# A change to a kernel

A Trainium2 kernel in Tile. Each change is traced through the code before it is run; then its result is given, and at the end why.

## The inputs

From the reference program:

~~~python
D_MODEL = 2048
BATCH = 1
SEQ = 512
DEPTH = 1
GRID_W = 64
MIX_DIM = D_MODEL
CONV_DIM = MIX_DIM // 2
NA_HEADS = 16
NA_HEAD_DIM = 64
NA_DIM = NA_HEADS * NA_HEAD_DIM
CONV_K = 31
WIN_H = 8
WIN_W = 16
IN_COLS = 2 * CONV_DIM + 3 * NA_DIM
D_FF = 5632
FFN_K = 3
EPS = 1e-6
kernel_name = "hybrid_conformer_conv_natten_convffn"
_drawn_inputs = setup_inputs
def setup_inputs(seed: int = 0) -> dict:
    key = jax.random.key(seed)
    ks = jax.random.split(key, 18)
    L = DEPTH
    def nrm(k, shape, scale):
        return jax.random.normal(k, shape, jnp.float32) * scale
    return {
        "x": nrm(ks[0], (BATCH, SEQ, D_MODEL), 1.0),
        "attn_norm_g": 1.0 + nrm(ks[1], (L, D_MODEL), 0.02),
        "w_in": nrm(ks[2], (L, D_MODEL, IN_COLS), D_MODEL ** -0.5),
        "conv_dw_w": nrm(ks[3], (L, CONV_K, CONV_DIM), CONV_K ** -0.5),
        "conv_dw_b": nrm(ks[4], (L, CONV_DIM), 0.02),
        "conv_ln_g": 1.0 + nrm(ks[5], (L, CONV_DIM), 0.02),
        "conv_ln_b": nrm(ks[6], (L, CONV_DIM), 0.02),
        "rpb": nrm(ks[7], (L, NA_HEADS, 2 * WIN_H - 1, 2 * WIN_W - 1), 0.1),
        "conv_out_g": 1.0 + nrm(ks[8], (L, CONV_DIM), 0.02),
        "na_out_g": 1.0 + nrm(ks[9], (L, NA_DIM), 0.02),
        "w_out": nrm(ks[10], (L, MIX_DIM, D_MODEL), MIX_DIM ** -0.5),
        "ffn_norm_g": 1.0 + nrm(ks[11], (L, D_MODEL), 0.02),
        "w_up": nrm(ks[12], (L, D_MODEL, 2 * D_FF), D_MODEL ** -0.5),
        "ffn_dw_w": nrm(ks[13], (L, FFN_K, 2 * D_FF), FFN_K ** -0.5),
        "ffn_dw_b": nrm(ks[14], (L, 2 * D_FF), 0.02),
        "w_down": nrm(ks[15], (L, D_FF, D_MODEL), D_FF ** -0.5),
        "final_norm_g": 1.0 + nrm(ks[16], (D_MODEL,), 0.02),
    }
def setup_inputs(seed=0):
    import zlib
    import numpy as np
    out = dict(_drawn_inputs(seed))
    spreads = {}
    factors = {'conv_dw_b': 2.711,
     'conv_ln_g': 4.234,
     'conv_ln_b': 4.912,
     'conv_out_g': 5.575,
     'na_out_g': 5.259,
     'ffn_norm_g': 5.03,
     'ffn_dw_b': 5.051,
     'final_norm_g': 2.902}
    for name, (base, spread) in spreads.items():
        noise = np.random.default_rng([zlib.crc32(name.encode()), seed]).standard_normal(out[name].shape)
        drawn = base * np.exp(spread * noise) if base else spread * noise
        out[name] = __import__('jax').numpy.asarray(drawn.astype(out[name].dtype))
    for name, factor in factors.items():
        out[name] = (out[name] * factor).astype(out[name].dtype)
    return out
~~~

## The kernel

This version passes the check below.

~~~python
from contextlib import ExitStack, contextmanager, nullcontext
import numpy as np
import concourse.bass as bass
import concourse.tile as tile
from concourse import mybir
from concourse.masks import make_identity
from concourse._compat import with_exitstack
F32 = mybir.dt.float32
F32R = mybir.dt.float32r
AF = mybir.ActivationFunctionType
ALU = mybir.AluOpType
AX = mybir.AxisListType
P = 128
D = 2048
S = 512
GW = 64
CONV = 1024
HEADS = 16
DH = 64
NA = 1024
CK = 31
WH = 8
WW = 16
FF = 5632
EPS = 1e-6
KD = D // P
NC_ = CONV // P
NP_ = HEADS // 2
NF = FF // P
U = 8
PAD = CK // 2
BLK = 16
NB = GW // BLK
HG = 8
KEYS = ((0, 0), (1, 0), (1, 1), (0, 2))
WITHIN = ((0, 1, 2, 3), (1, 0, 3, 2))
H = S // 2
NK = NF // 2
KEEP = 4
NT = 75
NR = 9
AHEAD = 3
FAR = 8
NW = 4
WARM = 11
SOONER = 100
TAPS = 4
NEG = -1.0e30
TURN = (3, 2, 4, 5, 1, 0, 6)
FIRST = (3, 2, 5, 0)
TURN2 = (3, 0, 4, 1, 2, 6, 5)
Q = D // 2 // S
TAIL = 4
ROW = 2048
ORDER = "aaaqqaqaaaqqaqqq"
NORM_AT = 5
LATER = (5, 6)
RA_AFTER = 5
PCOLS = [("g1", KD), ("dww", NC_ * CK), ("dwb", NC_), ("lng", NC_), ("lnb", NC_), ("cog", NC_),
         ("nag", NC_), ("g2", KD), ("fww", 2 * NF * 3), ("fwb", 2 * NF)]
POFF = {}
_o = 0
for _n, _w in PCOLS:
    POFF[_n] = _o
    _o += _w
NPAR = _o
@with_exitstack
def layer(ctx: ExitStack, tc: tile.TileContext, xT, xn, w_0, w_in, w_out, w_up, w_down, par, tab, g3, out):
    nc = tc.nc
    consts = ctx.enter_context(tc.tile_pool(name="consts", bufs=1))
    wpool = ctx.enter_context(tc.tile_pool(name="w", bufs=3))
    tp = ctx.enter_context(tc.tile_pool(name="t", bufs=NT))
    sm = ctx.enter_context(tc.tile_pool(name="sm", bufs=2))
    dram = ctx.enter_context(tc.tile_pool(name="dram", bufs=1, space=bass.MemoryType.DRAM))
    psm = ctx.enter_context(tc.tile_pool(name="psm", bufs=3, space=bass.MemoryType.PSUM))
    psa = ctx.enter_context(tc.tile_pool(name="psa", bufs=1, space=bass.MemoryType.PSUM))
    @contextmanager
    def shifted(by):
        at = tc.cur_priority
        tc.cur_priority = max(at + by, 0)
        yield
        tc.cur_priority = at + (tc.cur_priority - max(at + by, 0))
    def t2(name, dt=F32):
        return tp.tile([P, S], dt, tag="t2k", name=name)
    def t4(shape, name):
        return wpool.tile(shape, F32, tag="raw", name=name, bufs=NR)
    prm = consts.tile([P, NPAR], F32, name="prm")
    g1 = consts.tile([P, KD], F32, name="g1")
    nc.scalar.dma_start(g1, par[:, :KD])
    cuts = (0, 1, 2, 4, 8, 12, 16)
    first = []
    for k0, k1 in zip(cuts[:3], cuts[1:4]):
        first.append(t2("we")[:, :2 * (k1 - k0) * P])
        nc.scalar.dma_start(first[-1], w_0[:, 2 * k0 * P:2 * k1 * P])
    def pc(name, i):
        o = POFF[name] + i
        return prm[:, o:o + 1]
    ones_r = consts.tile([P, P], F32R, name="ones")
    ones = ones_r.bitcast(F32)
    nc.vector.memset(ones, 1.0)
    idle = t2("idle")
    nc.scalar.activation(idle[:, :1], ones[:, :1], AF.Sqrt)
    ps = psm.tile([P, S], F32, tag="mm", name="warm")
    for _ in range(WARM):
        nc.tensor.matmul(ps[:, :P], ones, ones, start=True, stop=True)
    ident = consts.tile([P, P], F32, name="ident")
    make_identity(nc, ident)
    def raw_unit(src, n):
        raw = t4([P, U * P], "raw")
        return raw, nc.sync.dma_start(raw[:, :n], src)
    def parts(raw, n):
        hi = wpool.tile([P, U * P], F32R, tag="whi", name="whi", bufs=NW)
        lo = wpool.tile([P, U * P], F32R, tag="wlo", name="wlo", bufs=NW)
        with tc.issue_after(copies.pop().ins) if copies else nullcontext():
            i = nc.scalar.activation(hi[:, :n], raw[:, :n], AF.Copy)
        j = nc.vector.tensor_sub(lo[:, :n], raw[:, :n], hi[:, :n].bitcast(F32))
        with tc.issue_after(j.ins), shifted(600):
            for _ in range(min(len(taps), TAPS)):
                taps.pop(0)()
        return hi, lo, i, j
    def unit(src, n):
        return parts(raw_unit(src, n)[0], n)[:2]
    tight, taps, copies = [], [], []
    def group(ps, ws, ms, first, last):
        for k, ((hi, _, wk), (mh, ml)) in enumerate(zip(ws, ms)):
            hi = hi[:, wk * P:(wk + 1) * P]
            nc.tensor.matmul(ps, hi, mh, start=first and k == 0, stop=False)
            nc.tensor.matmul(ps, hi, ml, start=False, stop=False)
        for k, ((_, lo, wk), (mh, _)) in enumerate(zip(ws, ms)):
            i = nc.tensor.matmul(ps, lo[:, wk * P:(wk + 1) * P], mh, start=False, stop=last and k == len(ws) - 1)
        return i
    steps, asteps = [], []
    def tick(behind):
        for todo in (steps, asteps):
            while todo:
                try:
                    with tc.issue_after(behind.ins):
                        next(todo[0])
                    break
                except StopIteration:
                    todo.pop(0)
    plan, made = [], []
    def weights():
        at = weights.at
        weights.at += 1
        for i in range(at, min(at + 1 + FAR, len(plan))):
            if i in sums:
                sums.pop(i)()
        while len(made) < min(at + 1 + AHEAD, len(plan)):
            made.append(plan[len(made)]())
        return made[at]
    weights.at = 0
    sums = {}
    A11, A12, A21, A22 = range(4)
    wsum = {c: [dram.tile([P, U * P], F32, name=f"ws{c}_{k}") for k in range(NK)] for c in (1, 2, 4, 6)}
    jobs = [(c, k) for c in (1, 4, 2, 6) for k in range(NK)]
    open_job = []
    def behind(i, ins):
        tc.add_manual_dep(i.ins, ins.ins.name,
                          mybir.DependencyInfo(mybir.DependencyClass.Sync, mybir.DependencyReason.DATA),
                          reason="behind")
    def sum_ahead(ins):
        job = jobs.pop(0) if jobs else None
        if job:
            c, k = job
            a = {1: w_down[k, A22], 2: w_down[k, A21], 4: wsum[1][k], 6: wsum[4][k]}[c]
            behind(nc.gpsimd.dma_start(wsum[c][k], a), ins)
        if open_job:
            c, k = open_job.pop()
            nc.gpsimd.dma_start(wsum[c][k], w_down[k, {1: A21, 2: A11, 4: A11, 6: A12}[c]], accum_op=ALU.add,
                                max_dma_last_dim=ROW)
        if job:
            open_job.append(job)
    def split(src, g, name):
        h, l = t2(name + "h", F32R), t2(name + "l", F32R)
        nc.scalar.activation(h, src, AF.Copy, scale=g)
        nc.vector.scalar_tensor_tensor(l, src, g, h.bitcast(F32), op0=ALU.mult, op1=ALU.subtract)
        return h, l
    def sum_sq(acc, src, first, to=slice(0, S)):
        if first:
            nc.scalar.activation(acc, src, AF.Square)
        else:
            q = t2("sq")[:, to]
            nc.scalar.activation(q, src, AF.Square)
            nc.vector.tensor_add(acc, acc, q)
    def stat():
        if where:
            return psa.tile([P, S], F32, tag="tr", name="st", bufs=2)
        return psa.tile([P, 2, S], F32, tag="sc", name="st")[:, 0]
    where = []
    def root_steps(sums, n, name, bank=None):
        v, r, y = (sm.tile([P, S // P], F32, tag="rs" + c, name="rs" + c) for c in "vry")
        h = sm.tile([P, S // P], F32R, tag="rsh", name="rsh")
        nc.vector.tensor_scalar(v, sums, 1.0 / n, EPS, op0=ALU.mult, op1=ALU.add)
        nc.scalar.activation(r, v, AF.Sqrt)
        nc.vector.tensor_mul(y, r, r)
        nc.vector.tensor_add(y, y, v)
        nc.vector.reciprocal(y, y)
        nc.vector.scalar_tensor_tensor(y, y, 2.0, r, op0=ALU.mult, op1=ALU.mult)
        nc.vector.tensor_copy(h, y)
        nc.vector.tensor_sub(v, y, h.bitcast(F32))
        dg = [t2("dg", F32R) for _ in range(2)]
        for d, x in zip(dg, (h.bitcast(F32), v)):
            for i in range(S // P):
                nc.vector.tensor_scalar(d[:, i * P:(i + 1) * P], ident, x[:, i:i + 1], None, op0=ALU.mult)
        yield
        ps = bank() if bank else stat()
        for i in range(2):
            nc.tensor.matmul(ps, ones_r, dg[i], start=i == 0, stop=i == 1)
        res = t2(name)
        nc.scalar.activation(res, ps, AF.Copy)
        return res
    def rsqrt_steps(acc, n, name, bank=None):
        ps = stat()
        for i in range(S // P):
            nc.tensor.matmul(ps[:, i:i + 1], acc[:, i * P:(i + 1) * P], ones[:, 0:1], start=True, stop=True)
        return (yield from root_steps(ps[:, :S // P], n, name, bank))
    xs, x1 = [], []
    pin = tc.keep_in_program_order
    def split_x(k, x):
        h, l = t2("xh", F32R), t2("xl", F32R)
        pin(nc.scalar.activation(h, x, AF.Copy, scale=g1[:, k:k + 1]))
        pin(nc.vector.scalar_tensor_tensor(l, x, g1[:, k:k + 1], h.bitcast(F32), op0=ALU.mult, op1=ALU.subtract))
        xs.append((h, l))
    def piece(raw, k0, k1):
        if k1 - k0 > 2:
            raw, i = raw_unit(w_0[:, 2 * k0 * P:2 * k1 * P], 2 * (k1 - k0) * P)
            pin(i)
            w = parts(raw, 2 * (k1 - k0) * P)
        else:
            w = t2("weh", F32R)[:, :2 * (k1 - k0) * P], t2("wel", F32R)[:, :2 * (k1 - k0) * P]
            w += nc.scalar.activation(w[0], raw, AF.Copy), nc.vector.tensor_sub(w[1], raw, w[0].bitcast(F32))
        pin(w[2])
        pin(w[3])
        return k0, k1, w[0], w[1]
    pieces, early = [], []
    for k in range(2):
        x = t2("x")
        pin(nc.sync.dma_start(x, xT[0][:, k * S:(k + 1) * S]))
        split_x(k, x)
        pieces.append(piece(first[k], k, k + 1))
    for p, at in ((1, 2), (2, 3), (3, 0), (4, 4), (5, 0), (6, 5), (7, 0)):
        x = t4([P, 2 * S], "x")
        pin(nc.sync.dma_start(x, xT[p]))
        for k in range(2):
            split_x(2 * p + k, x[:, k * S:(k + 1) * S])
        if at:
            pieces.append(piece(first[2] if at == 2 else None, cuts[at], cuts[at + 1]))
    squares = sm.tile([P, S // P, 2], F32, tag="ss", name="ss")
    for u in range(2):
        raw, i = raw_unit(w_in[NC_ + 1, :, u * U * P:(u + 1) * U * P], U * P)
        pin(i)
        for t in range(2 * u, 2 * u + 2):
            for i in range(2):
                x = t4([P, D // 2], "xn")
                pin(nc.sync.dma_start(x, xn[t * P:(t + 1) * P, i * D // 2:(i + 1) * D // 2]))
                if t == 2 * u and i == 0:
                    w = parts(raw, U * P)
                    pin(w[2])
                    pin(w[3])
                    early.append(w[:2])
                pin(nc.scalar.activation(x, x, AF.Square, accum_out=squares[:, t, i:i + 1]))
    last = pin(nc.sync.dma_start(prm, par))
    for i in range(6):
        plan.append(lambda i=i: early[i - 4] if i > 3 else None)
    a_, q_ = iter(range(NC_)), iter(range(NP_))
    for step in ORDER:
        i = next(a_ if step == "a" else q_)
        for n in ((NC_ + i, i) if step == "a" else (2 * NC_ + j * NP_ + i for j in range(3))):
            for u in range(KD // U):
                plan.append(lambda n=n, u=u: unit(w_in[n, :, u * U * P:(u + 1) * U * P], U * P))
    del plan[6:12]
    for half in range(2):
        for d in range(KD):
            plan.append(lambda half=half, d=d: unit(w_out[half, d], U * P))
    rstd, late = [], []
    def stats1():
        for _ in range(3):
            yield
        sums = sm.tile([P, S // P], F32, tag="s1", name="s1")
        nc.vector.tensor_reduce(sums, squares, axis=AX.X, op=ALU.add)
        rstd.append((yield from root_steps(sums, D, "rstd1")))
    steps.append(stats1())
    def project(n):
        ps = psm.tile([P, S], F32, tag="mm", name="pj")
        for u in range(KD // U):
            w = weights()
            m = group(ps, [(*w, k) for k in range(U)], xs[u * U:(u + 1) * U], u == 0, u == KD // U - 1)
            tick(m)
            if weights.at > 6 and weights.at % 2:
                sum_ahead(m)
            while late:
                late.pop()()
        return ps
    ys, ypair = [], []
    def glu(i):
        pg, pv = project(NC_ + i), project(i)
        late.append(lambda: gated(i, pg, pv))
    def first_glu():
        two = [psa.tile([P, S], F32, tag="tr", name="pj", bufs=2) for _ in range(2)]
        for n, (k0, k1, hi, lo) in enumerate(pieces):
            if n > 1:
                weights()
            for k in range(k0, k1):
                for x in range(2):
                    for i, ps in enumerate(two):
                        o = (2 * (k - k0) + i) * P
                        nc.tensor.matmul(ps, hi[:, o:o + P], xs[k][x], start=k == x == 0, stop=False)
            for k in range(k0, k1):
                for i, ps in enumerate(two):
                    o = (2 * (k - k0) + i) * P
                    m = nc.tensor.matmul(ps, lo[:, o:o + P], xs[k][0], start=False, stop=k == KD - 1)
            if n > 1:
                tick(m)
        late.append(lambda: gated(0, *two))
    def gated(i, pg, pv):
        g = t2("gate")
        nc.vector.tensor_mul(g, pg, rstd[0])
        nc.scalar.activation(g, g, AF.Sigmoid)
        nc.vector.tensor_mul(g, g, rstd[0])
        h = t2("ch")
        nc.vector.tensor_mul(h, pv, g)
        if i % 2 == 0:
            ypair.append(t4([P, 2, S], "y"))
        y = ypair[-1][:, i % 2]
        def tap(j):
            o = POFF["dww"] + i * CK + j
            a, b = max(PAD - j, 0), S + min(PAD - j, 0)
            if j == PAD:
                nc.vector.tensor_scalar(y, h, prm[:, o:o + 1], pc("dwb", i), op0=ALU.mult, op1=ALU.add)
            else:
                nc.vector.scalar_tensor_tensor(y[:, a:b], h[:, a + j - PAD:b + j - PAD], prm[:, o:o + 1], y[:, a:b],
                                               op0=ALU.mult, op1=ALU.add)
        taps.extend(lambda j=j: tap(j) for j in [PAD] + [j for j in range(CK) if j != PAD])
        ys.append(y)
    ma, ra = [], []
    def group_a():
        yield
        while taps:
            yield
        acc = t2("acc")
        nc.vector.tensor_add(acc, ys[0], ys[1])
        for i in range(2, NC_):
            nc.vector.tensor_add(acc, acc, ys[i])
        yield
        ps = psa.tile([P, 2, S], F32, tag="sc", name="st")[:, 0]
        nc.tensor.matmul(ps, ones, acc, start=True, stop=True)
        mu = t2("mu")
        nc.vector.tensor_scalar(mu, ps, 1.0 / CONV, None, op0=ALU.mult)
        acc = t2("acc")
        for i in range(NC_):
            nc.vector.tensor_sub(ys[i], ys[i], mu)
            sum_sq(acc, ys[i], i == 0)
        yield
        yield
        r = yield from rsqrt_steps(acc, CONV, "rln")
        acc = t2("acc")
        for i in range(NC_):
            nc.vector.tensor_mul(ys[i], ys[i], r)
            nc.scalar.activation(ys[i], ys[i], AF.Silu, scale=pc("lng", i), bias=pc("lnb", i))
            ma.append(split(ys[i], pc("cog", i), "ma"))
        for i in range(NC_):
            sum_sq(acc, ys[i], i == 0)
        for _ in range(RA_AFTER):
            yield
        ra.append((yield from rsqrt_steps(acc, CONV, "ra",
                                          lambda: psa.tile([P, S], F32, tag="po", name="st"))))
    mb, rb = [], []
    acc_na = t2("accna")
    def grid(t, c0, w):
        return t.rearrange("p (r c) -> p r c", c=GW)[:, :, c0:c0 + w]
    def qkv(p):
        got = []
        for j, nm in enumerate("qkv"):
            ps = project(2 * NC_ + j * NP_ + p)
            if nm == "q":
                t = t2(nm)
                by = "p (r b c) -> p r b c"
                nc.vector.tensor_mul(t.rearrange("p (b r c) -> p r b c", b=NB, r=WH),
                                     ps.rearrange(by, b=NB, r=WH), rstd[0].rearrange(by, b=NB, r=WH))
            else:
                t = t2(nm)
                by = "p (r g c) -> p r g c"
                nc.vector.tensor_mul(t.rearrange("p (g r c) -> p r g c", g=2 * NB, r=WH),
                                     ps.rearrange(by, g=2 * NB, r=WH), rstd[0].rearrange(by, g=2 * NB, r=WH))
            if nm == "k":
                ks = t2("ks")
                at = "p (n s k) -> p n s k"
                for i, by in enumerate((slice(1, NB), slice(0, NB - 1))):
                    nc.scalar.activation(ks.rearrange(at, s=2, k=DH)[:, :NB - 1, i], t.rearrange(at, s=2, k=DH)[:, by, i],
                                         AF.Copy)
                t = t, ks
            got.append(t)
        return got
    def attend(p, q, ks, v):
        hps = [slice(j * DH, (j + 1) * DH) for j in range(2)]
        vt, soft = [], []
        def turned_v():
            ps = psa.tile([P, NB, P], F32, tag="po", name="trv")
            for c in range(NB):
                m = nc.tensor.transpose(ps[:, c, :], v[:, c * P:(c + 1) * P], ident)
                if c:
                    pin(m)
            vt.extend(t2("vt").rearrange("p (c k) -> p c k", c=NB) for _ in range(2))
            nc.scalar.activation(vt[0], ps, AF.Copy)
            for hp, by in zip(hps, (slice(1, NB), slice(0, NB - 1))):
                nc.scalar.activation(vt[1][hp, :NB - 1], ps[hp, by], AF.Copy)
        def scores(b0, both, more=False):
            for i in range(2):
                b = b0 + i
                for j, hp in enumerate(hps):
                    m = nc.tensor.matmul(both[j][:, i, :], q[hp, b * P:(b + 1) * P],
                                         ks[KEYS[b][0]][hp, KEYS[b][1] * P:][:, :2 * P],
                                         start=True, stop=True)
                    if more or i or j:
                        pin(m)
        def softmax(both):
            two = tabs.pop(0)
            for j in range(2):
                tb = two[:, j]
                s = t2("s").rearrange("p (i k) -> p i k", i=2)
                nc.vector.scalar_tensor_tensor(s, both[j], DH ** -0.5, tb, op0=ALU.mult, op1=ALU.add)
                nm = sm.tile([P, 2], F32, tag="nm", name="nm")
                nc.vector.tensor_reduce(nm, s, axis=AX.X, op=ALU.max, negate=True)
                su = sm.tile([P, 2], F32, tag="su", name="su")
                for i in range(2):
                    nc.scalar.activation(s[:, i], s[:, i], AF.Exp, bias=nm[:, i:i + 1], accum_out=su[:, i:i + 1])
                nc.vector.reciprocal(su, su)
                for i in range(2):
                    nc.scalar.activation(s[:, i], s[:, i], AF.Copy, scale=su[:, i:i + 1])
                soft.append(s)
        pts = []
        def turn(two, more=False):
            for j in range(2):
                s, ps = soft.pop(0), two[j]
                for i in range(2):
                    for ch in range(2):
                        m = nc.tensor.transpose(ps[:, 2 * i + ch, :], s[:, i, ch * P:(ch + 1) * P], ident)
                        if more or i or j or ch:
                            pin(m)
        def turned_p(two):
            for ps in two:
                pt = t2("pt").rearrange("p (c k) -> p c k", c=4)
                with shifted(-SOONER):
                    i = nc.scalar.activation(pt, ps, AF.Copy)
                pts.append(pt)
            copies[:] = [i]
        def values(po, b0, more=False):
            for i in range(2):
                b = b0 + i
                for ch in range(2):
                    for j in (1, 0):
                        hp = hps[j]
                        m = nc.tensor.matmul(grid(po, b * BLK, BLK)[hp], vt[KEYS[b][0]][:, KEYS[b][1] + ch, hp],
                                             pts[b0 + j][:, 2 * i + ch, :], start=(ch == 0), stop=(ch == 1))
                        if more or (i, ch, j) != (0, 0, 1):
                            pin(m)
        tabs = []
        def table(b0):
            tb = t4([P, 2, 2, 2 * P], "tab")
            i = nc.sync.dma_start(tb, tab[2 * p:2 * p + 2, :, b0 // 2:b0 // 2 + 2].rearrange("h p k c -> p h k c"))
            if p == 0:
                pin(i)
            tabs.append(tb)
        table(0)
        table(2)
        yield
        both = psa.tile([P, 2, 2, 2 * P], F32, tag="sc", name="sc")
        both = [both[:, j] for j in range(2)]
        more = [psa.tile([P, 2, 2 * P], F32, tag="tr", name="sc", bufs=2) for _ in range(2)]
        turned_v()
        scores(0, both, True)
        scores(2, more, True)
        softmax(both)
        softmax(more)
        for _ in range(4 if p in LATER else 3):
            yield
        both = psa.tile([P, 2, 4, P], F32, tag="sc", name="trp")
        both = [both[:, j] for j in range(2)]
        more = [psa.tile([P, 4, P], F32, tag="tr", name="trp", bufs=2) for _ in range(2)]
        turn(both)
        turn(more, True)
        turned_p(both + more)
        yield
        po = psa.tile([P, S], F32, tag="po", name="po")
        values(po, 0)
        values(po, 2, True)
        ao = t2("ao")
        nc.scalar.activation(ao, po, AF.Copy)
        mb.append(split(ao, pc("nag", p), "mb"))
        sum_sq(acc_na, ao, p == 0)
        yield
    p, n = -1, 0
    for step in ORDER:
        if step == "a":
            if n < 2:
                with tc.issue_after(last.ins):
                    glu(n) if n else first_glu()
            else:
                glu(n)
            n += 1
            continue
        p += 1
        steps.append(attend(p, *qkv(p)))
        if p == NORM_AT:
            asteps.append(group_a())
    x2 = []
    for d in range(KD):
        xk = t2("x2")
        nc.sync.dma_start(xk, xT[d // 2][:, d % 2 * S:(d % 2 + 1) * S])
        x2.append(xk)
    def out_half(m, read):
        for d in range(KD):
            w = weights()
            ps = psm.tile([P, S], F32, tag="mm", name="po2")
            i = group(ps, [(*w, k) for k in range(U)], m, True, True)
            tick(i)
            if d % 3 == 0:
                sum_ahead(i)
            read(d, ps)
    wait = []
    def norm_b():
        rb.append((yield from rsqrt_steps(acc_na, NA, "rna")))
    def read_a(d, ps):
        wait.append((d, ps))
        while ra and wait:
            d, ps = wait.pop(0)
            t = t2("oa")
            nc.vector.tensor_mul(t, ps, ra[0])
            nc.vector.tensor_add(x2[d], x2[d], t)
    steps.append(norm_b())
    assert len(ma) == NC_
    out_half(ma, read_a)
    assert not steps and not asteps and not wait
    acc2 = t2("acc2")
    xt = dram.tile([S // P, P, D], F32, name="xt")
    comb = [[] for _ in range(7)]
    def halves(src, c):
        t = t2("xc", F32R)
        nc.scalar.activation(t[:, :H], src, AF.Copy)
        nc.vector.tensor_sub(t[:, H:], src, t[:, :H].bitcast(F32))
        comb[c].append(t)
    def turned(d):
        ps = psa.tile([P, S // P, P], F32, tag="tr", name="trx", bufs=2)
        for t in range(S // P):
            nc.tensor.transpose(ps[:, t, :], x2[d][:, t * P:(t + 1) * P], ident)
        r = t2("xt").rearrange("p (t k) -> p t k", t=S // P)
        nc.scalar.activation(r, ps, AF.Copy, scale=1.0 if d < KD // 2 else -1.0)
        nc.scalar.dma_start(xt[:, :, d * P:(d + 1) * P].rearrange("t p k -> p t k"), r)
    def after(d, ps):
        t = t2("oa")
        nc.vector.tensor_mul(t, ps, rb[0])
        nc.vector.tensor_add(x2[d], x2[d], t)
        t = t2("b")
        nc.scalar.activation(t, x2[d], AF.Copy, scale=pc("g2", d))
        bs[d % 2] = t[:, :H], t[:, H:]
        if d % 2 == 0:
            return
        (b11, b12), (b21, b22) = bs
        t, u = t2("t"), t2("t")
        t1, t2_, t3, t4_ = t[:, :H], t[:, H:], u[:, :H], u[:, H:]
        halves(b11, 3)
        nc.vector.tensor_sub(t3, b22, b12)
        halves(t3, 2)
        nc.vector.tensor_sub(t1, b11, b12)
        nc.vector.scalar_tensor_tensor(t2_, b22, -1.0, t1, op0=ALU.mult, op1=ALU.subtract)
        halves(t2_, 4)
        halves(b21, 5)
        halves(t1, 1)
        nc.vector.scalar_tensor_tensor(t4_, t2_, -1.0, b21, op0=ALU.mult, op1=ALU.subtract)
        halves(t4_, 0)
        halves(b22, 6)
        for i in (d - 1, d):
            sum_sq(acc2, x2[i], i == 0)
        for i in (d - 2, d - 1):
            if i >= 0:
                turned(i)
    bs = [None, None]
    rstd2 = []
    fwn = consts.tile([P, 3 * NF], F32, name="fwn")
    nc.vector.tensor_scalar(fwn, prm[:, POFF["fww"] + 3 * NF:POFF["fww"] + 6 * NF], -1.0, None, op0=ALU.mult)
    def stats2():
        rstd2.append((yield from rsqrt_steps(acc2, D, "rstd2")))
        turned(KD - 1)
    def factors(f, at):
        def load(q):
            a["q", q] = raw_unit(w_up[f, q], U * P)[0]
            return a["q", q]
        def summed(c, q1, q2):
            a[c] = raw_unit(w_up[f, q1], U * P)[0]
            nc.gpsimd.dma_start(a[c], w_up[f, q2], accum_op=ALU.add)
        def make(c):
            if c in plain and ("q", plain[c]) not in a:
                load(plain[c])
            if c in plain:
                return a["q", plain[c]]
            if c == 1:
                return a[1]
            if c == 4:
                add(a[2], a[2], load(A22))
            elif c == 6:
                add(a[2], a[2], a["q", A12])
            return a[2]
        a = {}
        plain = {0: A22, 3: A11, 5: A12}
        sums[at + TURN.index(2)] = lambda: summed(2, A21, A11)
        sums[at + TURN.index(1)] = lambda: summed(1, A22, A21)
        return [lambda c=c: parts(make(c), U * P)[:2] for c in TURN]
    add = nc.vector.tensor_add
    for f in range(NF):
        plan.extend(factors(f, len(plan)))
    order2 = [*range(NK - KEEP // 2, NK), *range(NK - KEEP // 2)]
    def unit2(c, k):
        return unit(wsum[c][k] if c in wsum else w_down[k, {0: A22, 3: A11, 5: A12}[c]], U * P)
    for c in TURN2:
        for k in order2:
            plan.append(lambda c=c, k=k: (unit2(c, k), pre.pop(0) if pre else operand(c, k)))
    out_half(mb, after)
    where.append(1)
    steps.append(stats2())
    pa = psa.tile([P, 2, S], F32, tag="sc", name="pu")[:, 0]
    pe = psa.tile([P, S], F32, tag="po", name="pu")
    pd_, pb, pc_ = (psm.tile([P, S], F32, tag="mm", name="pu") for _ in range(3))
    for x in (pe, pd_, pb):
        nc.tensor.matmul(x, comb[3][0][:, :P], comb[3][0], start=True, stop=True)
    def up(f, done):
        def product(c, ps, more):
            hi, lo = wt = weights()
            turns = [(part, n, k) for part, n in ((lo, H), (hi, S))[::-1 if c in FIRST else 1]
                     for k in range(U)]
            if f == 0 and c == 3:
                turns.sort(key=lambda a: a[2])
            for j, (part, n, k) in enumerate(turns):
                i = nc.tensor.matmul(ps[:, :n], part[:, k * P:(k + 1) * P], comb[c][k][:, :n],
                                     start=j == 0 and not more, stop=j == 2 * U - 1, skip_group_check=more)
                if j == 0 and tight:
                    pin(i)
            tick(i)
            done(TURN.index(c), i)
        def copied(to, ps):
            with shifted(-100):
                nc.scalar.activation(to, ps, AF.Copy)
        def folded(to, ps):
            nc.scalar.activation(to, ps[..., H:], AF.Copy)
            add(to, to, ps[..., :H])
        product(3, pa, False)
        tight[:] = [1] * (f > 0)
        copied(pd_, pa)
        product(2, pc_, False)
        w = t2("w")[:, :H]
        folded(w, pc_)
        product(4, pa, True)
        copied(pe, pa)
        product(5, pd_, True)
        g = t2("g")
        folded(g[:, :H], pd_)
        product(1, pa, True)
        copied(pb, pa)
        product(0, pe, True)
        v = t2("vl")
        by = v.rearrange("p (i t) -> p i t", i=2)
        folded(by[:, 1], pa)
        folded(by[:, 0], pe)
        add(by, by, w.unsqueeze(1).broadcast_to([P, 2, H]))
        product(6, pb, True)
        folded(g[:, H:], pb)
        return g, v
    def conv3(a, n):
        y = t2("uy")
        o = POFF["fww"] + 3 * n
        w, o = (prm, o) if n < NF else (fwn, o - POFF["fww"] - 3 * NF)
        nc.scalar.activation(y, a, AF.Identity, scale=w[:, o + 1:o + 2], bias=pc("fwb", n))
        nc.vector.scalar_tensor_tensor(y[:, 1:], a[:, :S - 1], w[:, o:o + 1], y[:, 1:], op0=ALU.mult, op1=ALU.add)
        nc.vector.scalar_tensor_tensor(y[:, :S - 1], a[:, 1:], w[:, o + 2:o + 3], y[:, :S - 1],
                                       op0=ALU.mult, op1=ALU.add)
        return y
    hs = [None] * NF
    hd = [dram.tile([P, S], F32, name=f"h{f}") for f in range(NF - KEEP)]
    def hidden(f, done):
        g, v = up(f, done)
        def finish():
            nc.vector.tensor_mul(g, g, rstd2[0])
            a = conv3(g, f)
            yield
            nc.vector.tensor_mul(v, v, rstd2[0])
            b = conv3(v, NF + f)
            yield
            nc.scalar.activation(a, a, AF.Silu)
            nc.vector.tensor_mul(a, a, b)
            if f < NF - KEEP:
                nc.sync.dma_start(hd[f], a)
            else:
                hs[f] = a
        if f == NF - 1:
            steps.append(finish())
        else:
            for _ in finish():
                pass
    def operand(c, k):
        if c in (3, 5, 6):
            src = hs[2 * k + (c != 3)][:, H if c == 6 else 0:][:, :H]
        else:
            (b11, b12), (b21, b22) = ((hs[i][:, :H], hs[i][:, H:]) for i in (2 * k, 2 * k + 1))
            t = t2("hc")
            src, m = t[:, :H], t[:, H:]
            if c == 2:
                nc.vector.tensor_sub(src, b22, b12)
            elif c == 1:
                nc.vector.tensor_sub(src, b11, b12)
            else:
                nc.vector.tensor_sub(m, b11, b12)
                nc.vector.scalar_tensor_tensor(src, b22, -1.0, m, op0=ALU.mult, op1=ALU.subtract)
                if c == 0:
                    nc.vector.scalar_tensor_tensor(src, src, -1.0, b21, op0=ALU.mult, op1=ALU.subtract)
        t = t2("ho", F32R)
        nc.scalar.activation(t[:, :H], src, AF.Copy)
        nc.vector.tensor_sub(t[:, H:], src, t[:, :H].bitcast(F32))
        return t
    back = [f for p in range(2) for f in range(p, NF - KEEP, 2)]
    pre = []
    def again(at, i):
        if at in (1, 3):
            pre.extend(operand(TURN2[0], k) for k in order2[len(pre):KEEP // 2 + (at > 1)])
        for _ in range(6):
            if back:
                f = back.pop(0)
                hs[f] = t2("h")
                behind(nc.gpsimd.dma_start(hs[f], hd[f]), i)
    def paced(at, i):
        if at == 3:
            sum_ahead(i)
    for f in range(NF):
        hidden(f, again if f == NF - 1 else paced)
    assert not jobs and not open_job and not back
    tight.clear()
    def four(first):
        if first:
            b = psa.tile([P, 2, S], F32, tag="sc", name="pd2")
            return [b[:, 0], b[:, 1]] + [psa.tile([P, S], F32, tag="tr", name="pd", bufs=2) for _ in range(2)]
        return [psm.tile([P, S], F32, tag="mm", name="pd") for _ in range(3)] + [psa.tile([P, S], F32, tag="po",
                                                                                         name="pd")]
    def product2(c, ps, more):
        def feed(got, banks, start, stop):
            for kind in range(3):
                for i in banks:
                    t, d = divmod(i, Q)
                    d = slice(d * S, (d + 1) * S)
                    for j, ((wh, wl), h) in enumerate(got):
                        o = H if kind == 1 else 0
                        w = wl if kind == 2 else wh
                        m = nc.tensor.matmul(ps[i], h[:, o + t * P:o + (t + 1) * P], w[:, d],
                                             start=start and not more and kind == 0 and j == 0,
                                             stop=stop and kind == 2 and j == len(got) - 1, skip_group_check=more)
            return m
        n = NK - TAIL if c == TURN2[-1] else NK
        for j in range(n):
            tick(feed([weights()], range(2 * Q), j == 0, j == NK - 1))
        if n < NK:
            got = [weights() for _ in range(NK - n)]
            assert not steps
            for i in range(2 * Q):
                feed(got, [i], False, True)
                yield i
    def rest(th, dh):
        r = []
        for i in range(2 * Q):
            t, d = divmod(i, Q)
            x = t2("xr")
            o = (Q * dh + d) * S
            nc.sync.dma_start(x, xt[2 * th + t][:, o:o + S])
            r.append(x)
        return r
    gs = []
    def factors3():
        for d in range(2 * Q):
            gs.append(t2("g3"))
            nc.sync.dma_start(gs[d], g3[:, d * S:(d + 1) * S])
            yield
        for g in gs[Q:]:
            nc.vector.tensor_scalar(g, g, -1.0, None, op0=ALU.mult)
            yield
    sq = [sm.tile([P, 2, 2 * Q], F32, tag="sq", name="sq") for _ in range(2)]
    def taken(x, ps):
        for a, b in zip(x, ps):
            add(a, a, b)
            yield
    def ready(x, ps, th, dh, only=range(2 * Q), fused=()):
        for i in only:
            t, d = divmod(i, Q)
            o = d + Q * (1 - dh)
            d += Q * dh
            add(x[i], x[i], ps[i])
            q = t2("sq")
            nc.scalar.activation(q, x[i], AF.Square, accum_out=sq[th][:, t, o:o + 1])
            if i not in fused:
                nc.vector.tensor_mul(x[i], x[i], gs[d])
            yield
    def all_but_one(th, t):
        m = sm.tile([P, 1], F32, tag="nm", name="rsm")
        nc.vector.tensor_reduce(m, sq[th][:, t, :2 * Q - 1], axis=AX.X, op=ALU.add)
        nc.vector.tensor_scalar(m, m, 1.0 / D, EPS, op0=ALU.mult, op1=ALU.add)
        return m
    def write(th, t, ys, most=None, fused=()):
        most = most or all_but_one(th, t)
        v, r, y = (sm.tile([P, 1], F32, tag="rs" + c, name="rs" + c) for c in "vry")
        last = sq[th][:, t, 2 * Q - 1:]
        nc.scalar.activation(r, last, AF.Sqrt, scale=1.0 / D, bias=most)
        nc.vector.tensor_scalar(v, last, 1.0 / D, most, op0=ALU.mult, op1=ALU.add)
        nc.vector.scalar_tensor_tensor(v, r, r, v, op0=ALU.mult, op1=ALU.add)
        nc.vector.reciprocal(v, v)
        nc.vector.tensor_scalar(y, v, r, 2.0, op0=ALU.mult, op1=ALU.mult)
        for d in reversed(range(Q)):
            for dh in range(2):
                i = t * Q + d
                x = ys[dh][i]
                if dh:
                    nc.scalar.activation(x, x, AF.Copy, scale=y)
                elif i in fused:
                    nc.vector.scalar_tensor_tensor(x, x, y, gs[d], op0=ALU.mult, op1=ALU.mult)
                else:
                    nc.vector.tensor_scalar(x, x, y, None, op0=ALU.mult)
                o = (Q * dh + d) * S
                (nc.scalar if dh else nc.sync).dma_start(out[(2 * th + t) * P:(2 * th + t + 1) * P, o:o + S], x)
                yield
    def run(c, ps, more):
        for _ in product2(c, ps, more):
            pass
    def then(*g):
        for x in g:
            yield from x
    a = four(True)
    run(3, a, False)
    e3 = rest(0, 0)
    steps.append(taken(e3, a))
    b = four(False)
    run(0, b, False)
    e0 = rest(0, 1)
    steps += [taken(e0, b), factors3()]
    run(4, a, True)
    e4 = rest(1, 0)
    steps.append(taken(e4, a))
    b = four(False)
    run(1, b, False)
    e1 = rest(1, 1)
    steps.append(taken(e1, b))
    run(2, a, True)
    steps += [ready(e0, a, 0, 1), ready(e1, a, 1, 1)]
    run(6, b, True)
    steps += [ready(e4, b, 1, 0), write(1, 0, (e4, e1)), write(1, 1, (e4, e1))]
    a = four(True)
    fused = [i for i in range(2 * Q) if i % Q == Q - 1]
    for i in product2(5, a, False):
        with shifted(-100):
            for _ in ready(e3, a, 0, 0, (i,), fused):
                pass
            if i % Q == Q - 2:
                most = all_but_one(0, i // Q)
        if i % Q == Q - 1:
            for _ in write(0, i // Q, (e3, e0), most, fused):
                pass
def _cols(a):
    return np.asarray(a).reshape(-1, P).T
def _units(w):
    k, n = w.shape
    return w.reshape(k // P, P, n // P, P).transpose(2, 1, 0, 3).reshape(n // P, P, k)
def kernel(**inputs):
    import concourse.bacc as bacc
    from concourse.bass_utils import run_bass_kernel_spmd
    a = {n: np.asarray(v) for n, v in inputs.items()}
    xT = np.ascontiguousarray(a["x"][0].T.reshape(KD // 2, 2, P, S).transpose(0, 2, 1, 3)).reshape(KD // 2, P, 2 * S)
    w_in = np.ascontiguousarray(_units(a["w_in"][0]))
    w_0 = np.ascontiguousarray(np.stack([w_in[NC_].reshape(P, KD, P), w_in[0].reshape(P, KD, P)], 2)).reshape(P, -1)
    wo = a["w_out"][0]
    w_out = np.stack([_units(wo[:CONV]), _units(wo[CONV:])])
    w_up = _units(a["w_up"][0])
    w_down = np.ascontiguousarray(a["w_down"][0].reshape(NK, 2, P, 2, U * P).transpose(0, 3, 1, 2, 4)
                                  .reshape(NK, 4, P, U * P))
    wu = w_up.reshape(2, NF, P, KD // 2, 2, P).transpose(1, 0, 4, 2, 3, 5).reshape(NF, 4, P, U * P)
    w_up = np.ascontiguousarray(wu)
    par = np.concatenate([
        _cols(a["attn_norm_g"][0]),
        a["conv_dw_w"][0].T.reshape(NC_, P, CK).transpose(1, 0, 2).reshape(P, -1),
        _cols(a["conv_dw_b"][0]), _cols(a["conv_ln_g"][0]), _cols(a["conv_ln_b"][0]),
        _cols(a["conv_out_g"][0]), _cols(a["na_out_g"][0]), _cols(a["ffn_norm_g"][0]),
        a["ffn_dw_w"][0].T.reshape(2 * NF, P, 3).transpose(1, 0, 2).reshape(P, -1),
        _cols(a["ffn_dw_b"][0])], axis=1)
    g3 = np.ascontiguousarray(np.broadcast_to(a["final_norm_g"], (P, D)))
    rpb = a["rpb"][0]
    qr, qc = np.divmod(np.arange(P), BLK)
    kg, kr, kc = np.unravel_index(np.arange(2 * P), (NB, WH, HG))
    tab = np.full((HEADS, 3, P, 2 * P), NEG, rpb.dtype)
    for kind, b in ((0, 0), (1, 1), (2, 3)):
        c = b * BLK + qc[:, None]
        swapped, at = KEYS[b]
        k = ((2 * at + swapped + np.array(WITHIN[swapped])[kg]) * HG + kc)[None, :]
        start = np.clip(c - WW // 2, 0, GW - WW)
        q_, k_ = np.nonzero((k >= start) & (k < start + WW))
        tab[:, kind, q_, k_] = rpb[:, kr[k_] - qr[q_] + WH - 1, (k - c)[q_, k_] + WW - 1]
    tab = np.ascontiguousarray(tab.transpose(0, 2, 1, 3))
    arrays = {"xT": xT, "xn": np.ascontiguousarray(a["x"][0]), "w_0": w_0, "w_in": w_in,
              "w_out": w_out, "w_up": w_up, "w_down": w_down,
              "par": np.ascontiguousarray(par), "tab": tab, "g3": g3}
    nc = bacc.Bacc("TRN2", target_bir_lowering=False, num_devices=1, dynamic_dma_scratch_size=1024)
    args = [nc.dram_tensor(f"in_{n}", v.shape, mybir.dt.from_np(v.dtype), kind="ExternalInput").ap()
            for n, v in arrays.items()]
    out = nc.dram_tensor("out_T", (S, D), F32, kind="ExternalOutput").ap()
    with tile.TileContext(nc) as tc:
        layer(tc, *args, out)
    r = run_bass_kernel_spmd(nc, [{f"in_{n}": v for n, v in arrays.items()}], core_ids=[0])
    return np.asarray(r.results[0]["out_T"])[None]
~~~

## The check

Each version is built for the chip and then run in the instruction-level simulator with its race detector on. The run must end, and the outputs must be finite and agree with the reference within bounds. A version can fail by a data race, a semaphore race, a deadlock, NaN or inf, wrong values, a read of memory that it has not written, or a refusal by the build. The simulator fills memory that was never written with NaN and refuses most reads of bytes that still belong to an earlier tile. Tile gives a tile its slot at its first write; tiles of one tag take their slots in the order in which the code first writes them, while other ready work may be reordered; a deadlock over slots is found when the kernel is built.

## Change 1, to the kernel above

~~~diff
--- before.py
+++ after.py
@@ -32,8 +32,10 @@
 BLK = 16
 NB = GW // BLK
 HG = 8
-KEYS = ((0, 0), (1, 0), (1, 1), (0, 2))
-WITHIN = ((0, 1, 2, 3), (1, 0, 3, 2))
+EDGE, MID = (0, 3), (1, 2)
+KEYS = ((0, 0, 3 * DH), (1, 0, 4 * DH), (1, 2 * DH, 4 * DH), (0, 5 * DH, 3 * DH))
+ATEDGE = ((0, 0), (1, 1)), ((1, 2), (2, 3))
+ATMID = ((0, 0), (1, 1)), ((2, 1), (3, 2))
 H = S // 2
 NK = NF // 2
 KEEP = 4
@@ -392,6 +394,8 @@
                 t = t, ks
             got.append(t)
         return got
+    edge = t2("edge").rearrange("p (c k) -> p c k", c=NB)
+    nc.vector.memset(edge, 0.0)
     def attend(p, q, ks, v):
         hps = [slice(j * DH, (j + 1) * DH) for j in range(2)]
         vt, soft = [], []
@@ -401,25 +405,24 @@
                 m = nc.tensor.transpose(ps[:, c, :], v[:, c * P:(c + 1) * P], ident)
                 if c:
                     pin(m)
-            vt.extend(t2("vt").rearrange("p (c k) -> p c k", c=NB) for _ in range(2))
-            nc.scalar.activation(vt[0], ps, AF.Copy)
-            for hp, by in zip(hps, (slice(1, NB), slice(0, NB - 1))):
+            vt.extend((edge, t2("vt").rearrange("p (c k) -> p c k", c=NB)))
+            nc.scalar.activation(edge[:, ::NB - 1], ps[:, ::NB - 1], AF.Copy)
+            for n, (hp, by) in enumerate(zip(hps, (slice(1, NB), slice(0, NB - 1)))):
+                nc.scalar.activation(edge[hp, n + 1], ps[hp, n + 1], AF.Copy)
                 nc.scalar.activation(vt[1][hp, :NB - 1], ps[hp, by], AF.Copy)
-        def scores(b0, both, more=False):
-            for i in range(2):
-                b = b0 + i
+        def scores(pair, both, more=False):
+            for i, b in enumerate(pair):
+                swapped, at, w = KEYS[b]
                 for j, hp in enumerate(hps):
-                    m = nc.tensor.matmul(both[j][:, i, :], q[hp, b * P:(b + 1) * P],
-                                         ks[KEYS[b][0]][hp, KEYS[b][1] * P:][:, :2 * P],
+                    m = nc.tensor.matmul(both[j][:, i, :], q[hp, b * P:(b + 1) * P], ks[swapped][hp, at:at + w],
                                          start=True, stop=True)
                     if more or i or j:
                         pin(m)
-        def softmax(both):
-            two = tabs.pop(0)
+        def softmax(both, w, tb):
             for j in range(2):
-                tb = two[:, j]
-                s = t2("s").rearrange("p (i k) -> p i k", i=2)
-                nc.vector.scalar_tensor_tensor(s, both[j], DH ** -0.5, tb, op0=ALU.mult, op1=ALU.add)
+                flat = t2("s")[:, :2 * w]
+                s = flat.rearrange("p (i k) -> p i k", i=2)
+                nc.vector.scalar_tensor_tensor(s, both[j], DH ** -0.5, tb(j), op0=ALU.mult, op1=ALU.add)
                 nm = sm.tile([P, 2], F32, tag="nm", name="nm")
                 nc.vector.tensor_reduce(nm, s, axis=AX.X, op=ALU.max, negate=True)
                 su = sm.tile([P, 2], F32, tag="su", name="su")
@@ -428,63 +431,58 @@
                 nc.vector.reciprocal(su, su)
                 for i in range(2):
                     nc.scalar.activation(s[:, i], s[:, i], AF.Copy, scale=su[:, i:i + 1])
-                soft.append(s)
+                soft.append(flat)
         pts = []
         def turn(two, more=False):
             for j in range(2):
                 s, ps = soft.pop(0), two[j]
-                for i in range(2):
-                    for ch in range(2):
-                        m = nc.tensor.transpose(ps[:, 2 * i + ch, :], s[:, i, ch * P:(ch + 1) * P], ident)
-                        if more or i or j or ch:
-                            pin(m)
+                for c in range(ps.shape[1]):
+                    m = nc.tensor.transpose(ps[:, c, :], s[:, c * P:(c + 1) * P], ident)
+                    if more or c or j:
+                        pin(m)
         def turned_p(two):
             for ps in two:
-                pt = t2("pt").rearrange("p (c k) -> p c k", c=4)
+                pt = t2("pt")[:, :ps.shape[1] * P].rearrange("p (c k) -> p c k", k=P)
                 with shifted(-SOONER):
                     i = nc.scalar.activation(pt, ps, AF.Copy)
                 pts.append(pt)
             copies[:] = [i]
-        def values(po, b0, more=False):
-            for i in range(2):
-                b = b0 + i
-                for ch in range(2):
+        def values(po, pair, pt, places, more=False):
+            for i, b in enumerate(pair):
+                for n, (c, g) in enumerate(places[i]):
                     for j in (1, 0):
                         hp = hps[j]
-                        m = nc.tensor.matmul(grid(po, b * BLK, BLK)[hp], vt[KEYS[b][0]][:, KEYS[b][1] + ch, hp],
-                                             pts[b0 + j][:, 2 * i + ch, :], start=(ch == 0), stop=(ch == 1))
-                        if more or (i, ch, j) != (0, 0, 1):
+                        m = nc.tensor.matmul(grid(po, b * BLK, BLK)[hp], vt[KEYS[b][0]][:, g, hp],
+                                             pt[j][:, c, :], start=n == 0, stop=n == 1)
+                        if more or (i, n, j) != (0, 0, 1):
                             pin(m)
-        tabs = []
-        def table(b0):
-            tb = t4([P, 2, 2, 2 * P], "tab")
-            i = nc.sync.dma_start(tb, tab[2 * p:2 * p + 2, :, b0 // 2:b0 // 2 + 2].rearrange("h p k c -> p h k c"))
+        we, wm = KEYS[0][2], KEYS[1][2]
+        te, tm = t4([P, 2, 2 * we], "tab"), t4([P, 2, wm], "tab")
+        for tb, at in ((te, slice(0, 2 * we)), (tm, slice(2 * we, None))):
+            i = nc.sync.dma_start(tb, tab[2 * p:2 * p + 2, :, at].rearrange("h p k -> p h k"))
             if p == 0:
                 pin(i)
-            tabs.append(tb)
-        table(0)
-        table(2)
         yield
-        both = psa.tile([P, 2, 2, 2 * P], F32, tag="sc", name="sc")
-        both = [both[:, j] for j in range(2)]
-        more = [psa.tile([P, 2, 2 * P], F32, tag="tr", name="sc", bufs=2) for _ in range(2)]
+        both = psa.tile([P, 2, S], F32, tag="sc", name="sc")
+        both = [both[:, j, :2 * we].rearrange("p (i k) -> p i k", i=2) for j in range(2)]
+        more = [psa.tile([P, 2, wm], F32, tag="tr", name="sc", bufs=2) for _ in range(2)]
         turned_v()
-        scores(0, both, True)
-        scores(2, more, True)
-        softmax(both)
-        softmax(more)
+        scores(EDGE, both, True)
+        scores(MID, more, True)
+        softmax(both, we, lambda j: te[:, j].rearrange("p (i k) -> p i k", i=2))
+        softmax(more, wm, lambda j: tm[:, j].unsqueeze(1).broadcast_to([P, 2, wm]))
         for _ in range(4 if p in LATER else 3):
             yield
         both = psa.tile([P, 2, 4, P], F32, tag="sc", name="trp")
-        both = [both[:, j] for j in range(2)]
+        both = [both[:, j, :3] for j in range(2)]
         more = [psa.tile([P, 4, P], F32, tag="tr", name="trp", bufs=2) for _ in range(2)]
         turn(both)
         turn(more, True)
         turned_p(both + more)
         yield
         po = psa.tile([P, S], F32, tag="po", name="po")
-        values(po, 0)
-        values(po, 2, True)
+        values(po, EDGE, pts[:2], ATEDGE)
+        values(po, MID, pts[2:], ATMID, True)
         ao = t2("ao")
         nc.scalar.activation(ao, po, AF.Copy)
         mb.append(split(ao, pc("nag", p), "mb"))
@@ -887,16 +885,19 @@
     g3 = np.ascontiguousarray(np.broadcast_to(a["final_norm_g"], (P, D)))
     rpb = a["rpb"][0]
     qr, qc = np.divmod(np.arange(P), BLK)
-    kg, kr, kc = np.unravel_index(np.arange(2 * P), (NB, WH, HG))
-    tab = np.full((HEADS, 3, P, 2 * P), NEG, rpb.dtype)
-    for kind, b in ((0, 0), (1, 1), (2, 3)):
+    tab = np.full((HEADS, P, 2 * KEYS[0][2] + KEYS[1][2]), NEG, rpb.dtype)
+    o = 0
+    for b in (0, 3, 1):
         c = b * BLK + qc[:, None]
-        swapped, at = KEYS[b]
-        k = ((2 * at + swapped + np.array(WITHIN[swapped])[kg]) * HG + kc)[None, :]
+        swapped, at, w = KEYS[b]
+        g = np.arange(at, at + w) // DH
+        g = g + 1 + np.where(g % 2, -1, 1) if swapped else g
+        kr, kc = np.divmod(np.arange(w) % DH, HG)
+        k = (g * HG + kc)[None, :]
         start = np.clip(c - WW // 2, 0, GW - WW)
         q_, k_ = np.nonzero((k >= start) & (k < start + WW))
-        tab[:, kind, q_, k_] = rpb[:, kr[k_] - qr[q_] + WH - 1, (k - c)[q_, k_] + WW - 1]
-    tab = np.ascontiguousarray(tab.transpose(0, 2, 1, 3))
+        tab[:, q_, o + k_] = rpb[:, kr[k_] - qr[q_] + WH - 1, (k - c)[q_, k_] + WW - 1]
+        o += w
     arrays = {"xT": xT, "xn": np.ascontiguousarray(a["x"][0]), "w_0": w_0, "w_in": w_in,
               "w_out": w_out, "w_up": w_up, "w_down": w_down,
               "par": np.ascontiguousarray(par), "tab": tab, "g3": g3}
~~~

### Trace

1. The hunks, in order.
- Constants: `KEYS` becomes (swapped, element offset, width), widths 192, 256, 256, 192; new `EDGE`, `MID`, `ATEDGE`, `ATMID`.
- New persistent tile `edge` (tag `t2k`), zeroed by `nc.vector.memset`.
- `turned_v`: `vt[0]` is `edge`, filled by three ScalarE copies from PSUM tag `po`.
- `scores`, `softmax`: pair and width arguments; `soft` holds flat tiles.
- `turn`: loops over `ps.shape[1]` chunks; `turned_p`: one copy per tile, its view sized by `ps.shape[1]`.
- `values`: chunk pairs `(c, g)`.
- Tables `te` [P,2,384], `tm` [P,2,256], tag `raw`; views of tags `sc`, `tr`.
- Host `tab` becomes [16,128,640].

2. Key layout. `t` for k and v is "(g r c)" with 8 groups of 64: group g holds grid columns 8g..8g+7. The `ks` copies write `[:, :NB - 1, i]`: position (n,0) takes group 2n+2 and (n,1) takes group 2n+1, for n=0..2. So ks holds groups [2,1,4,3,6,5], and elements 384..511 are never written.

3. Score reads, `ks[swapped][hp, at:at + w]`.
- b=0: t[0:192], groups 0,1,2, columns 0..23. Query c=15 has start 7, needs 7..22. Covered.
- b=3: t[320:512], groups 5,6,7, columns 40..63. c=48 has start 40; c=63 clips to 48. Covered.
- b=1: ks[0:256], groups 2,1,4,3, columns 8..39. c=16 start 8, c=31 needs up to 38.
- b=2: ks[128:384], groups 4,3,6,5, columns 24..55. c=32 start 24, c=47 needs up to 54.
Does any read reach the unwritten ks tail? The highest end is 128+256=384, exactly its start.

4. Host table. b=0: g=0,1,2 at o=0. b=3: `arange(320,512)//64` gives 5,6,7; `arange(w) % DH` is valid since 320 is 5·64; o=192. b=1: g=0..3 gives 0+1+1=2, 1+1-1=1, 4, 3, matching step 3; o=384, end 640 = 2·192+256. The conditional binds as `(g+1+where) if swapped else g`. Is one table right for both b=1 and b=2? b=2's keys and queries are both 16 columns further, and starts 8..39 fall within 0..48 unclipped, so k−c and the mask agree. The assignment `tab[:, q_, o + k_]` has shape (16,n) on both sides.

5. Table DMAs. `tab[2p:2p+2, :, 0:384]` as "p h k" matches te; `384:` gives 256 and matches tm. Runs are 1536 B and 1024 B, sizes 3 KiB and 2 KiB per partition, inside the 4 KiB `raw` slot. Two `raw` tiles per call, in the same place, so the demand on NR=9 is not raised. `te[:, j]` split i=2 gives block 0 then block 3, the order of `EDGE`.

6. Score PSUM. `both[j]` is bank j of `sc`, columns 0:192 (i=0) and 192:384 (i=1). `more[j]` is [P,2,256], one bank each. j=0 and j=1 are different row tiles (partitions 0:64, 64:128); the Trainium skill, PSUM — Partial Sum Buffer, warns that different row tiles writing one bank together collide. Here j selects the bank, so each row tile has its own. Each matmul is start and stop; the second start clears bits, not data, so i=0's scores survive. `softmax` reads only 0:384 of `both[j]`, all written.

7. Softmax operands. `scalar_tensor_tensor` has one PSUM input and one SBUF input, within the one-PSUM-input limit. For MID the SBUF input is `tm[:, j]` with a step-0 middle dim; it starts at partition 0 and the repeat stays within the partition row. Masked entries are −1e30, and each query row has 128 live keys, so the max is finite and the sum is at least 1. No inf arises.

8. Transposes. `soft` order is E0, E1, M0, M1. For edge, flat has 384 columns and `both[:, j, :3]` has shape[1]=3: chunk 0 = b0 groups (0,1), chunk 1 = b0 group 2 on partitions 0:64 and b3 group 5 on 64:128, chunk 2 = b3 groups (6,7). For mid: chunks (2,1),(4,3) of b1 and (4,3),(6,5) of b2. `turned_p` copies 3 chunks into `t2("pt")[:, :384]`, reading only transposed PSUM. `pts[:2]` is edge, `pts[2:]` mid, indexed by j.

9. `edge` contents. `ps[:, c]` has group 2c on partitions 0:64 and 2c+1 on 64:128. `::3` writes chunks 0 and 3: groups (0,1), (6,7). n=0 writes `edge[0:64, 1]` = group 2; n=1 writes `edge[64:128, 2]` = group 5. `edge[64:128, 1]` and `edge[0:64, 2]` are read by the K=128 matmuls; who writes them? Only the memset, issued before any `attend`, and no later copy touches them, so they remain 0. `vt[1]`: partitions 0:64 of chunk n take group 2n+2, 64:128 take 2n+1, giving (2,1),(4,3),(6,5); chunk 3 unwritten.

10. `values`.
- b0: (c0,g0) groups (0,1) on (0,1); (c1,g1) group 2 on group 2, b3's probabilities on zeros.
- b3: (c1,g2) b0's probabilities on zeros, group 5 on group 5; (c2,g3) groups (6,7).
- b1: (0,0),(1,1); b2: (2,1),(3,2), matching step 8. g never reaches 3 in `vt[1]`.
The probabilities are finite, so the zero products add 0. In chunk 1 the free axis is the 128 queries of each block in the same (r,c) order, so output columns line up.

11. Accumulation in `po`. Per block the order is n0 j1, n0 j0, n1 j1, n1 j0. j1 writes partitions 64:128 and j0 0:64, different quadrants, so one start does not clear the other group's bits. The next block's start comes after both groups have closed; the Trainium skill, TensorE: Matmul & The Clock Gate, states matmuls start and end in program order, and the `pin` calls hold that order, with only (0,0,1) unpinned. All four blocks are written before `ao` reads the bank.

12. Sharing `edge` across p. Can attend(p+1) overwrite it before values(p) is traced? `tick` advances only `todo[0]`, so attend(p) runs to its end first; values(p) is traced before turned_v(p+1). Tile then orders the ScalarE write after the TensorE reads. A cycle would need values(p) to wait on p+1 work, but turned_v(p+1) already needs the single `po` slot that values(p) and `ao` release, so the new edge points the same way. The memset precedes the first copy as a tracked write-after-write.

13. Slots of `t2k`. `edge` takes one of NT=75 slots at the memset and holds it until values(7), while the per-call `vt` drops from two tiles to one. During a call the count is equal; between calls it is one higher. At the first glu, xs holds 32 tiles plus a few, well below 75. Between late calls xs 32, mb up to 14, ma 16, q, k, ks, v and gate tiles add up near the limit, but at those moments s, pt and vt[1], several tiles alive inside a call, are free. The peak stays inside a call, where the count is equal. After values(7) the slot is released. The removed `table` helper carried no wait beyond the p==0 pin, which is kept.

14. Weighing. No certain fault was found. The possible ones, in order: a slot deadlock from the longer life of `edge` (step 13, not summed exactly), then a builder refusal of the strided or broadcast views. The riskiest new access is the K=128 read of `edge[64:128, 1]` and `edge[0:64, 2]`, closed by `nc.vector.memset(edge, 0.0)`. The version is expected to pass.

Verdict before the run: it passes the check (chance of passing: 82 in 100).

### Result

The version passed the check. It also gave the right result on a Trainium2 chip.

## Why change 1 passed

A near version failed with a data race:

~~~text
PsumBankConflict: PSUM bank conflict (core 0): PE WRITE(po_1306) and the earlier PE WRITE(po_1306) both use PSUM bank 7, partitions 64-95, and nothing orders them: the earlier instruction is PE instruction #618 and engine PE is only synchronized with PE instructions through #583. PSUM collision: two Tensor Engine matmuls from different row tiles (stationary operands at SBUF partitions 0 and 64, tiling mode 64x64) write the same PSUM bank quadrant (partitions 64-127 and 64-127) without ordering. The PE array runs different row tiles of one tiling mode concurrently; on trn2 this is NRT error 1004 (PSUM_COLLISION) at 4 or more fp32 columns per matmul and silently wrong sums at 1-2 columns.
[cut]
~~~

From that version to this one:

~~~diff
--- before.py
+++ after.py
@@ -35,7 +35,6 @@
 EDGE, MID = (0, 3), (1, 2)
 KEYS = ((0, 0, 3 * DH), (1, 0, 4 * DH), (1, 2 * DH, 4 * DH), (0, 5 * DH, 3 * DH))
-ALL, LOW, HIGH = slice(0, P), slice(0, DH), slice(DH, P)
-ATEDGE = ((0, ALL), (1, LOW)), ((1, HIGH), (2, ALL))
-ATMID = ((0, ALL), (1, ALL)), ((2, ALL), (3, ALL))
+ATEDGE = ((0, 0), (1, 1)), ((1, 2), (2, 3))
+ATMID = ((0, 0), (1, 1)), ((2, 1), (3, 2))
 H = S // 2
 NK = NF // 2
@@ -396,4 +395,6 @@
             got.append(t)
         return got
+    edge = t2("edge").rearrange("p (c k) -> p c k", c=NB)
+    nc.vector.memset(edge, 0.0)
     def attend(p, q, ks, v):
         hps = [slice(j * DH, (j + 1) * DH) for j in range(2)]
@@ -405,7 +406,8 @@
                 if c:
                     pin(m)
-            vt.extend(t2("vt").rearrange("p (c k) -> p c k", c=NB) for _ in range(2))
-            nc.scalar.activation(vt[0], ps, AF.Copy)
-            for hp, by in zip(hps, (slice(1, NB), slice(0, NB - 1))):
+            vt.extend((edge, t2("vt").rearrange("p (c k) -> p c k", c=NB)))
+            nc.scalar.activation(edge[:, ::NB - 1], ps[:, ::NB - 1], AF.Copy)
+            for n, (hp, by) in enumerate(zip(hps, (slice(1, NB), slice(0, NB - 1)))):
+                nc.scalar.activation(edge[hp, n + 1], ps[hp, n + 1], AF.Copy)
                 nc.scalar.activation(vt[1][hp, :NB - 1], ps[hp, by], AF.Copy)
         def scores(pair, both, more=False):
@@ -448,11 +450,9 @@
         def values(po, pair, pt, places, more=False):
             for i, b in enumerate(pair):
-                for n, (c, rows) in enumerate(places[i]):
-                    swapped, at, w = KEYS[b]
-                    g = (at + c * P - i * w) // P if rows != HIGH else at // P
+                for n, (c, g) in enumerate(places[i]):
                     for j in (1, 0):
                         hp = hps[j]
-                        m = nc.tensor.matmul(grid(po, b * BLK, BLK)[hp], vt[swapped][rows, g, hp],
-                                             pt[j][rows, c, :], start=n == 0, stop=n == 1)
+                        m = nc.tensor.matmul(grid(po, b * BLK, BLK)[hp], vt[KEYS[b][0]][:, g, hp],
+                                             pt[j][:, c, :], start=n == 0, stop=n == 1)
                         if more or (i, n, j) != (0, 0, 1):
                             pin(m)
~~~

The exposed place is chunk 1 of the edge probabilities, which holds block 0's group 2 on partitions 0:64 and block 3's group 5 on 64:128. The near version contracted each half alone, `vt[swapped][rows, g, hp]` with `(1, LOW)` for block 0 and `(1, HIGH)` for block 3. The rule comes from the Trainium skill, PSUM — Partial Sum Buffer, and the message agrees: matmuls from different row tiles of one tiling mode must not write the same bank quadrant unsynchronised. The pair is the j=1 matmul of `(1, LOW)` and the j=1 matmul of `(1, HIGH)`, the only two in `values` that fit the message: stationary operands at partitions 0 and 64, both 64x64, both writing `po` partitions 64-127. Disjoint columns and `pin` give no protection; the message says that the PE array runs different row tiles concurrently, so issue order does not keep the two writes apart.

This version reads `vt[KEYS[b][0]][:, g, hp]` and `pt[j][:, c, :]`, all 128 rows, so every `values` matmul uses the same row tile. The unwanted half is cancelled by zeros: `nc.vector.memset(edge, 0.0)` fills `edge[64:128, 1]` and `edge[0:64, 2]`, and the copies `edge[:, ::NB - 1]` and `edge[hp, n + 1]` leave those halves alone. `scores` also uses two row tiles, but `both[j]` gives each its own bank. The chip run gave the right result.

The trace in hindsight. The forecast was right. Steps 9 and 10 decided it: the K=128 reads meet the memset's zeros. The row-tile rule was applied to `scores` in step 6 but never stated for `po`; step 11 leaned on program order, sufficient only because all rows are read.

Step 4 says "starts 8..39"; b=1 starts at 8..23 and b=2 at 32−8=24 to 47−8=39, so that range is correct. Step 13 is false at "xs 32, mb up to 14, ma 16": these 62 tiles are never held together, because `mb` has at most 12 tiles while `project` still reads `xs`; the `values` of call 6, which brings it to 14, is traced only in `out_half`. The sum was also left as a guess rather than completed. The pass settles the slot deadlock and the refusal doubts.

To carry over. When a change narrows a contraction to half the partitions, list each matmul's stationary start partition beside its PSUM bank and quadrant; two row tiles of one tiling mode that write the same bank quadrant without ordering collide even on disjoint columns. If full-height operands with zero padding are used instead, find the write of the zeros and confirm no later copy covers them.
